# A change to a kernel

A Trainium2 kernel in Tile for eight cores. Each change is traced through the code before it is run; then its result is given, and at the end why.

## The inputs

From the reference program:

~~~python
D_MODEL = 1024
BATCH = 1
SEQ = 512
DEPTH = 2
DEC_BATCH = 1
DEC_SEQ = 1024
PAST_LEN = 128
HEAD_DIM = 64
A_HEADS = 8
A_KV_HEADS = 2
A_GROUP = A_HEADS // A_KV_HEADS
WINDOW = 128
BLOCK = 128
N_BUCKETS = 32
MAX_DIST = 128
B_HEADS = 4
B_NOPE = 64
B_ROPE = 32
B_V = 64
Q_RANK = 192
KV_RANK = 128
ROPE_THETA = 10000.0
Q_BLOCK = 128
C_HEADS = 4
GRID_W = 64
KH_MAX = 8
KW = 16
A_W = A_HEADS * HEAD_DIM
A_KV_W = A_KV_HEADS * HEAD_DIM
B_W = B_HEADS * B_V
C_W = C_HEADS * HEAD_DIM
MIX_W = A_W + B_W + C_W
IN_SIZES = (A_W, A_KV_W, A_KV_W, A_W,
            Q_RANK, KV_RANK, B_ROPE, B_W,
            C_W, C_W, C_W, C_W)
IN_W = sum(IN_SIZES)
DEEPNORM_ALPHA = (2 * DEPTH) ** 0.25
DEEPNORM_BETA = (8 * DEPTH) ** -0.25
LN_EPS = 1e-5
RMS_EPS = 1e-6
NEG = -1e30
kernel_name = 'hybrid_parallel_heads_encoder'
_drawn_inputs = setup_float32
def setup_float32(seed: int = 0) -> dict:
    key = jax.random.key(0)
    ks = jax.random.split(key, 20)
    f32 = jnp.float32
    nrm = lambda k, shape: jax.random.normal(k, shape, dtype=f32)
    col_scale = jnp.concatenate([
        jnp.full((n,), DEEPNORM_BETA if i in (2, 10) else 1.0, dtype=f32)
        for i, n in enumerate(IN_SIZES)])
    return {
        'x_prompt': nrm(ks[0], (BATCH, SEQ, D_MODEL)),
        'x_sample': nrm(ks[1], (DEC_BATCH, DEC_SEQ, D_MODEL)),
        'ln_in_g': 1.0 + 0.02 * nrm(ks[2], (D_MODEL,)),
        'ln_in_b': 0.02 * nrm(ks[3], (D_MODEL,)),
        't5_table': 0.1 * nrm(ks[4], (N_BUCKETS, A_HEADS)),
        'w_in': nrm(ks[5], (DEPTH, D_MODEL, IN_W)) * (D_MODEL ** -0.5) * col_scale,
        'w_uq': nrm(ks[6], (DEPTH, Q_RANK, B_HEADS * (B_NOPE + B_ROPE))) * (Q_RANK ** -0.5),
        'q_norm_g': 1.0 + 0.02 * nrm(ks[7], (DEPTH, Q_RANK)),
        'kv_norm_g': 1.0 + 0.02 * nrm(ks[8], (DEPTH, KV_RANK)),
        'w_uk': nrm(ks[9], (DEPTH, KV_RANK, B_HEADS * B_NOPE)) * (KV_RANK ** -0.5),
        'w_uv': nrm(ks[10], (DEPTH, KV_RANK, B_HEADS * B_V)) * (KV_RANK ** -0.5) * DEEPNORM_BETA,
        'sink': 0.5 * nrm(ks[11], (DEPTH, A_HEADS)),
        'rpb': 0.1 * nrm(ks[12], (DEPTH, C_HEADS, 2 * KH_MAX - 1, 2 * KW - 1)),
        'w_out': nrm(ks[13], (DEPTH, MIX_W, D_MODEL)) * (MIX_W ** -0.5) * DEEPNORM_BETA,
        'ln_g': 1.0 + 0.02 * nrm(ks[14], (DEPTH, D_MODEL)),
        'ln_b': 0.02 * nrm(ks[15], (DEPTH, D_MODEL)),
    }
def setup_float32(seed=0):
    import zlib
    import numpy as np
    out = dict(_drawn_inputs(seed))
    spreads = {}
    factors = {'ln_in_g': 2.79,
     'ln_in_b': 2.975,
     't5_table': 8.0,
     'w_uq': 7.892,
     'q_norm_g': 8.0,
     'kv_norm_g': 8.0,
     'w_uk': 8.0,
     'w_uv': 6.987,
     'sink': 64.0,
     'rpb': 8.0,
     'w_out': 3.045}
    for name, (base, spread) in spreads.items():
        noise = np.random.default_rng([zlib.crc32(name.encode()), seed]).standard_normal(out[name].shape)
        drawn = base * np.exp(spread * noise) if base else spread * noise
        out[name] = __import__('jax').numpy.asarray(drawn.astype(out[name].dtype))
    for name, factor in factors.items():
        out[name] = (out[name] * factor).astype(out[name].dtype)
    return out
def setup_inputs():
    return {k: jnp.asarray(v).astype(jnp.bfloat16) for k, v in setup_float32(0).items()}
~~~

## The kernel

This version passes the check below. Parts that the changes do not touch are left out, as marked.

~~~python
import math
import numpy as np
import concourse.bass as bass
from concourse import mybir
from concourse.libnrt import PhysicalAddress, get_dma_mask_from_physical, logical_to_physical_core_id
F32 = mybir.dt.float32
F16 = mybir.dt.float16
BF16 = mybir.dt.bfloat16
ALU = mybir.AluOpType
ACT = mybir.ActivationFunctionType
AX = mybir.AxisListType
NEG = -1e30
DEPTH = 2
ALPHA = (2 * DEPTH) ** 0.25
LN_EPS = 1e-5
RMS_EPS = 1e-6
SCALE_B = 96.0 ** -0.5
GROUPS = [list(range(8))]
TOK = (("s", 128, 0), ("p", 64, 128))
def input_shard_spec():
    ax = ("core_a", "core_b", "hbm")
    return {"x_prompt": (None, ax, None), "x_sample": (None, ax, None)}
def _bucket(rel):
    n = np.abs(rel)
    nf = np.maximum(n, 1).astype(np.float32)
    large = 8 + (np.log(nf / np.float32(8)) / np.float32(math.log(16.0)) * np.float32(8)).astype(np.int32)
    large = np.minimum(large, 15)
    return np.where(rel > 0, 16, 0) + np.where(n < 8, n, large)
def _consts():
    c = {}
# ... lines 31 to 51 left out
    for i in range(8):
        st = 2 * min(max(i - 2, 0), 3)
        for a in range(2):
            r = 2 * i + a
            r0 = min(max(r - 4, 0), 8)
            for j in range(10):
                rm[i, a, :, j, :] = out if r0 <= st + j < r0 + 8 else True
    c["maskC"] = rm.reshape(8, 128, 640)[:, ::-1] * np.float32(-NEG)
    mp = np.broadcast_to(out[None, ::-1, None, :], (2, 64, 8, 64)).reshape(128, 512)
    c["maskCp"] = mp * np.float32(-NEG)
    return c
def kernel(tc, ins, outs):
    import ml_dtypes
    nc = tc.nc
    cst = _consts()
    inl = lambda a, dt, n: nc.inline_tensor(np.ascontiguousarray(a.astype(dt)), name=n)
    bf = ml_dtypes.bfloat16
    d_t5oh = inl(cst["t5oh"], bf, "c_t5oh")
# ... lines 70 to 78 left out
    V, S, P, T = nc.vector, nc.scalar, nc.gpsimd, nc.tensor
    I32 = mybir.dt.int32
    RB = "R p f -> S p R f"
    with (
        tc.sbuf_pool(name="const", bufs=1) as cp,
        tc.sbuf_pool(name="small", bufs=2) as sp,
        tc.sbuf_pool(name="weights", bufs=1) as wpn,
        tc.sbuf_pool(name="work", bufs=1) as wp,
        tc.psum_pool(name="psS", bufs=2) as psS,
        tc.psum_pool(name="psM", bufs=2) as psM,
        tc.psum_pool(name="psT", bufs=2) as psT,
        tc.tile_pool(name="dram", bufs=1, space=bass.MemoryType.DRAM) as dp,
    ):
        def mm():
            return psM.tile([128, 512], F32, name="mm")
        def load(name, shape, dt, src, eng=nc.sync, pool=None, **kw):
            t = (pool or cp).tile(shape, dt, name=name, **kw)
            eng.dma_start(out=t[:], in_=src)
            return t
        xin = {}
        for n, m, _ in TOK:
            src = ins["x_sample" if n == "s" else "x_prompt"]
            xin[n] = load(f"xin_{n}", [m, 1024], BF16, src[0, :, :], pool=wp, tag={"s": "cvw", "p": "ckp"}[n])
        gb = wp.tile([54, 128], BF16, name="gb")
# ... lines 103 to 105 left out
        t5 = wp.tile([33, 8], BF16, name="t5")
# ... lines 107 to 119 left out
        def after(inst, dep):
            tc.add_manual_dep(inst.ins, dep.ins.name, mybir.DependencyInfo(mybir.DependencyClass.Sync, mybir.DependencyReason.DATA))
        chunks = {"kv": (512, 768), "ckv": (2144, 2656), "b": (1280, 1888), "q": (0, 512), "cq": (1888, 2144), "ag": (768, 1280), "cg": (2656, 2912)}
        def load_win(l, names, w, behind=None):
            wsrc = ins["w_in"][l, :, :].rearrange("(k p) c -> p k c", p=128)
            for nme in names:
                a, b = chunks[nme]
                t = wpn.tile([128, 8, b - a], BF16, name=f"w_{nme}")
                i = nc.sync.dma_start(out=t[:], in_=wsrc[:, :, a:b])
                if behind is not None:
                    after(i, behind)
                w[nme] = (t, a)
            return w
        def load_wout(l, behind):
            r = []
            for j, nme in enumerate(("q", "ag")):
                t = wpn.tile([128, 8, 512], BF16, name=f"w_{nme}")
                after(nc.sync.dma_start(out=t[:], in_=ins["w_out"][l, :, j * 512:(j + 1) * 512].rearrange("(k p) c -> p k c", p=128)), behind)
                r.append(t)
            return r
        win0 = load_win(0, ("b", "kv", "ckv"), {})
        rpn = wp.tile([24, 8, 64], BF16, name="rpn", tag="kw")
        V.memset(rpn[:], 0.0)
        nc.gpsimd.dma_start(out=rpn[4:19, :, 0:31], in_=ins["rpb"][:, :, :, :].rearrange("l h r c -> r (l h) c"))
        dC = dp.tile([8, 24, 64], BF16, name="dC")
        rope = load("rope", [128, 2, 192], F32, d_rope[bass.ds(pid, 1), :, :].rearrange("o p (z c) -> (o p) z c", z=2))
        wuqs = cp.tile([128, 2, 2, 384], BF16, name="wuq")
        nc.sync.dma_start(out=wuqs[:, 0, :, :], in_=ins["w_uq"][:, 0:128, :].rearrange("l p c -> p l c"))
        nc.sync.dma_start(out=wuqs[0:64, 1, :, :], in_=ins["w_uq"][:, 128:192, :].rearrange("l p c -> p l c"))
        wks = load("wuk", [128, 2, 256], BF16, ins["w_uk"][:, :, :].rearrange("l p c -> p l c"), nc.sync, wp)
        wuvs = load("wuv", [128, 2, 256], BF16, ins["w_uv"][:, :, :].rearrange("l p c -> p l c"), nc.sync)
        sk16 = load("sink", [128, 16], BF16, ins["sink"][:, :].rearrange("(o l) n -> o (l n)", o=1).to_broadcast([128, 16]), nc.sync)
        nc.sync.dma_start(out=dC[:, :, :].rearrange("a r c -> r a c"), in_=rpn[:])
        load_win(0, ("q", "cq"), win0)
        maskC_ = load("maskC", [128, 640], BF16, d_maskC[bass.ds(pid, 1), :, :].rearrange("o p c -> (o p) c"), pool=wp)
        maskC = maskC_[:]
        id32 = cp.tile([128, 128], F32, name="id32")
        V.tensor_copy(id32[:], idbf)
        id16 = cp.tile([128, 128], F16, name="id16")
        V.tensor_copy(id16[:], idbf)
        wuqr, wukd = [], []
        def permute_w(l):
            wr = cp.tile([128, 2, 2, 4, 32], BF16, name=f"wuqr{l}")
            for k, kk in ((0, 128), (1, 64)):
                wv_ = wuqs[0:kk, k, l, :].rearrange("p (h d) -> p h d", h=4)
                P.tensor_copy(wr[0:kk, k, 0, :, :], wv_[:, :, 64:96])
                P.tensor_copy(wr[0:kk, k, 1, :, 0:16], wv_[:, :, 80:96])
                P.tensor_copy(wr[0:kk, k, 1, :, 16:32], wv_[:, :, 64:80])
            wuqr.append(wr)
            wd = cp.tile([128, 4, 2, 64], BF16, name=f"wukd{l}")
            for e in range(2):
                P.tensor_copy(wd[:, :, e, :], wks[:, l, :].rearrange("p (h d) -> p h d", h=4))
            wukd.append(wd)
        ones = cp.tile([128, 128], F32, name="ones")
        v_ones = V.memset(ones[:], 1.0 / 1024)
        zero4 = cp.tile([128, 4], F32, name="zero4")
        V.memset(zero4[:], 0.0)
        ocol = {}
        for v in (192, 128):
            ocol[v] = cp.tile([128, 1], F32, name=f"ocol{v}")
            V.memset(ocol[v][:], 1.0 / v)
        def rsqrt(r, v, iv, av):
            c = 0.703952253
            V.tensor_single_scalar(iv, v.bitcast(I32), 1, op=ALU.logical_shift_right)
            V.tensor_scalar(r.bitcast(I32), iv, -1.0, float(0x5F1FFFF9), op0=ALU.mult, op1=ALU.add)
            for a, b, m in ((-c, 2.38924456 * c, 1), (-0.5, 1.5, 1)):
                V.tensor_tensor(av, r, r, op=ALU.mult)
                V.scalar_tensor_tensor(av, av, a, v, op0=ALU.mult, op1=ALU.mult)
                V.scalar_tensor_tensor(r, av, b, r, op0=ALU.add, op1=ALU.mult)
        def rsqrt_act(r, v):
            V.reciprocal(r, v)
            S.activation(r, r, ACT.Sqrt)
        def early_table(func, behind):
            d = sp.tile([128, 1], F32, name="dummy")
            after(S.activation(d[:], ones[:, 0:1], func), behind)
        def warm(n, dep):
            ps = mm()
            for i in range(n):
                after(T.matmul(ps[:, 0:128], idbf, pack[:, 0:128], start=True, stop=True), dep)
        def spread(ps_ap, colS, colP, p0):
            T.transpose(ps_ap[:, 0:128], colS.to_broadcast([128, 128]), id32[:])
            T.transpose(ps_ap[:, 128:192], colP[p0:p0 + 64, :].to_broadcast([64, 128]), id32[p0:p0 + 64, p0:p0 + 64])
        def colzero(ps):
            T.matmul(ps[:, 0:4], id32[:], zero4[:], start=True, stop=False)
        def colsum(ps, c, src, k, one, stop=False):
            T.matmul(ps[:, c:c + 1], src[0:k, 0:128], one[0:k, :], start=False, stop=False)
            T.matmul(ps[:, c + 1:c + 2], src[0:k, 64:192], one[0:k, :], start=False, stop=stop)
        gbT = cp.tile([128, 54], F32, name="gbT")
        x = cp.tile([128, 8, 192], F32, name="x")
        gcol = {-1: (0, 8), 0: (16, 32), 1: (24, 40)}
        xt = {}
        def new_x():
            xt["h"] = wp.tile([128, 8, 192], F16, name="xh")
            xt["l"] = wp.tile([128, 8, 192], F16, name="xl")
        def normalize(l, centred, R):
            g0, b0 = gcol[l]
            for j in range(4):
                t = wp.tile([128, 2, 192], F32, name="lnt", tag="tmp", bufs=3)
                V.tensor_tensor(t[:], centred(j, t), R[:, None, :].to_broadcast([128, 2, 192]), op=ALU.mult)
                for k in (2 * j, 2 * j + 1):
                    g, b = gbT[:, g0 + k:g0 + k + 1], gbT[:, b0 + k:b0 + k + 1]
                    S.activation(xt["h"][:, k, :], t[:, k % 2, :], ACT.Identity, scale=g, bias=b)
                    P.tensor_scalar(x[:, k, :], t[:, k % 2, :], g, b, op0=ALU.mult, op1=ALU.add)
            for j in range(4):
                sl = slice(2 * j, 2 * j + 2)
                V.tensor_tensor(xt["l"][:, sl, :], x[:, sl, :], xt["h"][:, sl, :], op=ALU.subtract)
        v5 = wp.tile([8, 1024], BF16, name="v5", tag="Q2")
        for i in range(2):
            ps = psM.tile([128, 512], F32, name="mm")
            T.matmul(ps[0:8, :], t5[:], t5oh[:, i * 512:(i + 1) * 512], start=True, stop=True)
            S.mul(v5[:, i * 512:(i + 1) * 512], ps[0:8, :], -1.0)
        d5 = dp.tile([8, 1024], BF16, name="d5")
        nc.sync.dma_start(out=d5[:, :], in_=v5[:])
        b5 = d5[:, :]
        early_table(ACT.Sqrt, v_ones)
        pts = psT.tile([128, 1024], BF16, name="tp")
        ptp = psT.tile([128, 1024], BF16, name="tp")
# ... lines 237 to 241 left out
        mv = sp.tile([128, 2, 2], F32, name="ln_mv")
        V.memset(mv[:], 1.0)
        for z, (n, m, _) in enumerate(TOK):
            st = sp.tile([128, 2, 6], F32, name="ln_st")
            for i in range(2):
                V.bn_stats(out=st[0:m, i, :], in_=xin[n][:, i * 512:(i + 1) * 512])
            V.bn_aggr(out=mv[0:m, z, :], in_=st[0:m, :, :].rearrange("p a b -> p (a b)"))
        V.tensor_copy(gbT[:, 0:16], ptp[:, 512:528])
        r4 = sp.tile([128, 2], F32, name="ln_r4")
        rv = sp.tile([128, 2], F32, name="ln_v2")
# ... lines 252 to 256 left out
        rn = wp.tile([128, 2, 192], F32, name="rn", tag="qrt")
        S.copy(rn[:], bc[:, 0:384].rearrange("p (z t) -> p z t", z=2))
        warm(28, v_add)
        new_x()
        def centred(j, t):
            for o, m, ps in ((0, 128, pts), (128, 64, ptp)):
                V.tensor_tensor(t[:, :, o:o + m], ps[:, 2 * j * m:(2 * j + 2) * m].rearrange("p (k t) -> p k t", k=2),
                                rn[:, 1:2, o:o + m].to_broadcast([128, 2, m]), op=ALU.subtract)
            return t[:]
        normalize(-1, centred, rn[:, 0, :])
        def late_consts():
            pt = psT.tile([128, 1024], BF16, name="tp")
            T.transpose(pt[:, 0:54], gb[:], idbf[0:54, 0:54])
            V.tensor_copy(gbT[:, 16:54], pt[:, 16:54])
            V.tensor_scalar_mul(gbT[:, 50:54], gbT[:, 50:54], SCALE_B)
        biasA = cp.tile([128, 8, 385], BF16, name="biasA")
        biasAp = cp.tile([128, 4, 321], BF16, name="biasAp")
        def skew(base, off, n_q, n_h, h_stride, n_k):
            return bass.AP(tensor=base.tensor, offset=base.offset + off, ap=[[1, n_q], [h_stride, n_h], [1, n_k]])
        bC = dC[:, :, :]
        def load_biasC(l):
            bc_ = cp.tile([128, 4, 640], BF16, name="biasC")
            bcp_ = cp.tile([128, 2, 512], BF16, name="biasCp")
            nc.sync.dma_start(out=bc_[:], in_=skew(bC, uP * 128 + (l * 6144 + 80), 128, 4, 1536, 640))
            for e in range(2):
                nc.sync.dma_start(out=bcp_[e * 64:(e + 1) * 64, :, :],
                                  in_=skew(bC, (11 - pid) * 64 + (l * 6144 + e * 1536 + 15 - 63), 64, 2, 3072, 512))
            return bc_, bcp_
        biasC, biasCp = load_biasC(0)
        load_win(0, ("cg", "ag"), win0)
        def masks_C(eng, behind=None):
            for b, m, n in ((biasC, maskC, 4), (biasCp, maskCp, 2)):
                for h in range(n):
                    i = eng.tensor_tensor(b[:, h, :], m, b[:, h, :], op=ALU.subtract)
                    if behind is not None:
                        after(i, behind)
        cnt = [0]
        def evac(out, in_):
            cnt[0] += 1
            (S.copy if cnt[0] % 3 else V.tensor_copy)(out, in_)
        for l in range(DEPTH):
            if l == 0:
                WD = win0
            else:
                WD = load_win(l, chunks, {}, qt_done)
            hp = l == 0
            xh, xl = xt["h"], xt["l"]
            def W(k, a, b):
                for t, c0 in WD.values():
                    if c0 <= a and b <= c0 + t.shape[2]:
                        return t[:, k, a - c0:b - c0]
                raise KeyError((a, b))
            permute_w(l)
            wb = WD["b"][0]
            wmix = wp.tile([128, 8, 128], BF16, name="wmix", tag="ckw")
            P.tensor_copy(wmix[:, :, 0:64], wb[:, :, 128:192])
            P.tensor_copy(wmix[:, :, 64:96], wb[:, :, 320:352])
            P.tensor_copy(wmix[:, :, 96:112], wb[:, :, 336:352])
            P.tensor_copy(wmix[:, :, 112:128], wb[:, :, 320:336])
            def projT(ps_ap, lhs_of_k, hl=False):
                for k in range(8):
                    i = T.matmul(ps_ap, lhs_of_k(k), xh[:, k, :], start=k == 0, stop=k == 7 and not hl)
                    if hl:
                        i = T.matmul(ps_ap, lhs_of_k(k), xl[:, k, :], start=False, stop=k == 7)
                return i
            snd1 = wp.tile([128, 960], F16, name="snd1")
            nv = 512 if hp else 256
            g1 = wp.tile([128, 8, 960], F16, name="g1")
            sndp = wp.tile([64, 384 + nv], F16, name="sndp")
            gp = wp.tile([128, 8, 384 + nv], F16, name="gp")
            snd2 = wp.tile([128, 1536 + nv], F16, name="snd2")
            g2 = wp.tile([128, 8, 1536 + nv], F16, name="g2")
            if l == 0:
                late_consts()
            pl = psS.tile([128, 1024], F32, name="S")
            pA, pB, pC = pl[:, 0:192], pl[:, 192:384], pl[:, 512:704]
            for i, xx in enumerate((xh, xl)):
                for k in range(8):
                    f, e = i == 0 and k == 0, i == 1 and k == 7
                    T.matmul(pC, W(k, 1472, 1600), xx[:, k, :], start=f, stop=e)
                    T.matmul(pA, W(k, 1280, 1408), xx[:, k, :], start=f, stop=False)
                    T.matmul(pB, wmix[:, k, :], xx[:, k, :], start=False, stop=e)
            sq = wp.tile([128, 3, 192], F32, name="sq3")
            cn = wp.tile([128, 3, 192], F32, name="cn", tag="og")
# ... lines 341 to 344 left out
            st = psT.tile([128, 512], F32, name="tp")
            colzero(st)
            colsum(st, 2, sq[:, 2, :], 128, ocol[128])
            colsum(st, 0, sq[:, 0, :], 128, ocol[192])
            colsum(st, 0, sq[:, 1, :], 64, ocol[192], True)
            vv = sp.tile([128, 4], F32, name="rms_v")
            V.tensor_scalar_add(vv[:], st[:, 0:4], RMS_EPS)
            rr = sp.tile([128, 4], F32, name="rms_r")
            ri = sp.tile([128, 4], I32, name="rs_i")
            ra = sp.tile([128, 4], F32, name="rs_a")
            X1 = snd2[:, 0:768].rearrange("p (h t) -> p h t", h=4)
            X2 = snd2[:, 768:1536].rearrange("p (h t) -> p h t", h=4)
            krt = wp.tile([128, 2, 192], F32, name="krt", tag="gtB")
            rsqrt(rr[:], vv[:], ri[:], ra[:])
            V.tensor_tensor(krt[64:96, 0, :], cn[64:96, 1, :], rope[64:96, 0, :], op=ALU.mult)
            V.tensor_tensor(krt[64:96, 1, :], cn[96:128, 1, :], rope[96:128, 1, :], op=ALU.mult)
            V.tensor_tensor(krt[64:96, 0, :], krt[64:96, 0, :], krt[64:96, 1, :], op=ALU.add)
            krb = krt[64:96, 0:1, :].to_broadcast([32, 4, 192])
            P.tensor_copy(X2[64:96, :, :], krb)
            kl1 = wp.tile([128, 192], F16, name="kl1", tag="qt")
            P.tensor_tensor(kl1[96:128, :], krt[64:96, 0, :], X2[64:96, 0, :], op=ALU.subtract)
            P.tensor_copy(X2[96:128, :, :], kl1[96:128, None, :].to_broadcast([32, 4, 192]))
            bc = psT.tile([128, 512], F32, name="tp")
            spread(bc[:, 192:384], rr[:, 2:3], rr[:, 3:4], 64)
            spread(bc[:, 0:192], rr[:, 0:1], rr[:, 1:2], 64)
            lc = lambda c: gbT[:, c + l:c + l + 1]
            ch = wp.tile([128, 3, 192], F16, name="ch")
            cl = wp.tile([128, 3, 192], F16, name="cl")
            V.scalar_tensor_tensor(cn[:, 2, :], cn[:, 2, :], lc(48), bc[:, 192:384], op0=ALU.mult, op1=ALU.mult)
            S.copy(ch[:, 2, :], cn[:, 2, :])
            V.tensor_tensor(cl[:, 2, :], cn[:, 2, :], ch[:, 2, :], op=ALU.subtract)
            V.scalar_tensor_tensor(cn[:, 0, :], cn[:, 0, :], lc(50), bc[:, 0:192], op0=ALU.mult, op1=ALU.mult)
            V.scalar_tensor_tensor(cn[0:64, 1, :], cn[0:64, 1, :], lc(52)[0:64, :], bc[0:64, 0:192], op0=ALU.mult, op1=ALU.mult)
            S.copy(ch[:, 0:2, :], cn[:, 0:2, :])
            V.tensor_tensor(cl[:, 0:2, :], cn[:, 0:2, :], ch[:, 0:2, :], op=ALU.subtract)
            ta = psS.tile([128, 2, 512], F32, name="S")
# ... lines 381 to 396 left out
            for h0 in (0, 2):
                ps = mm()
                for h in (h0, h0 + 1):
                    for j, c in enumerate((ch, cl)):
                        up = T.matmul(ps[:, (h - h0) * 192:(h - h0 + 1) * 192], wukd[l][:, h, :, :], c[:, 2, :], start=j == 0, stop=j == 1)
                if l == 0 and h0 == 0:
                    after(nc.sync.dma_start(out=biasA[:, :, 0:384], in_=skew(b5, uA * 128 + (256 - 127), 128, 8, 1024, 384)), up)
                    for e in range(2):
                        after(nc.sync.dma_start(out=biasAp[e * 64:(e + 1) * 64, :, 0:320], in_=skew(b5, uP * 64 + (256 - 63 + e * 1024), 64, 4, 2048, 320)), up)
                pv = ps[:, 0:384].rearrange("p (h t) -> p h t", h=2)
                S.copy(X1[:, h0:h0 + 2, :], pv)
                V.tensor_tensor(X2[0:64, h0:h0 + 2, :], pv[0:64], X1[0:64, h0:h0 + 2, :], op=ALU.subtract)
            for n, m, o in TOK:
                ps = mm()
                for j, c in enumerate((ch, cl)):
                    T.matmul(ps[0:m, 0:256], c[:, 2, o:o + m], wuvs[:, l, :], start=j == 0, stop=j == 1)
                dst = snd2[:, 1536:1536 + nv] if n == "s" else sndp[:, 384:384 + nv]
                S.copy(dst[:, 0:256], ps[0:m, 0:256])
                if hp:
# ... lines 416 to 421 left out
            def four(blocks):
                ps = psS.tile([128, 2, 512], F32, name="S")
                for i, (a, hl) in enumerate(blocks):
                    out = ps[:, i // 2, (i % 2) * 192:(i % 2) * 192 + 192]
                    projT(out, lambda k: W(k, a, a + 128), hl=hl)
                return ps[:, :, 0:384]
            aq = wp.tile([128, 4, 192], F16, name="aq")
            ps = psS.tile([128, 2, 512], F32, name="S")
# ... lines 430 to 437 left out
            gtA = wp.tile([128, 6, 192], F16, name="gtA")
            gtB = wp.tile([128, 2, 192], F32, name="gtB")
            def silu2(dst, ps, nz):
                th = wp.tile([128, 2, 384], F32, name="th", tag="sq3")
                S.activation(th[:, 0:nz, :], ps, ACT.Tanh, scale=0.5)
                V.scalar_tensor_tensor(dst, th[:, 0:nz, :], 1.0, ps, op0=ALU.add, op1=ALU.mult)
            cq = wp.tile([128, 2, 128], F16, name="cq")
            qbd = wp.tile([128, 2, 2, 64], F16, name="qbd")
# ... lines 446 to 452 left out
            Q1 = wp.tile([128, 4, 192], F16, name="Q1")
            Q2 = wp.tile([128, 4, 192], F16, name="Q2")
            kcs = [(0, 128, ch), (0, 128, cl), (1, 64, ch), (1, 64, cl)]
            ps = mm()
            for j in range(2):
                for i, (k, kk, c) in enumerate(kcs):
                    for e in range(2):
                        h = 2 * j + e
                        T.matmul(ps[e * 64:(e + 1) * 64, j * 192:(j + 1) * 192], wuqs[0:kk, k, l, h * 96:h * 96 + 64], c[0:kk, k, :], start=i == 0, stop=i == 3)
            pv = ps[:, 0:384].rearrange("p (j t) -> p j t", j=2)
            qt = wp.tile([128, 2, 192], F16, name="qt")
# ... lines 464 to 470 left out
            for z in range(2):
                for i, (k, kk, c) in enumerate(kcs):
                    T.matmul(ps[:, z * 192:(z + 1) * 192], wuqr[l][0:kk, k, z, :, :], c[0:kk, k, :], start=i == 0, stop=i == 3)
            qrt = wp.tile([128, 2, 192], F32, name="qrt")
            V.tensor_tensor(qrt[:], ps[:, 0:384].rearrange("p (z t) -> p z t", z=2), rope[:], op=ALU.mult)
            for h in range(4):
                sl = slice(32 * h, 32 * h + 32)
                V.tensor_tensor(Q2[64:96, h, :], qrt[sl, 0, :], qrt[sl, 1, :], op=ALU.add)
            P.tensor_copy(Q2[96:128, :, :], Q2[64:96, :, :])
            silu2(gtA[:, 0:4, :].rearrange("p (z b) t -> p z (b t)", z=2), four([(768 + 128 * i, False) for i in range(4)]), 2)
            silu2(gtB[:].rearrange("p b t -> p (b t)")[:, None, :], four([(1632, hp), (1760, hp)])[:, 0:1, :], 1)
            if l == 0:
                masks_C(V)
# ... lines 484 to 487 left out
            kw = wp.tile([128, 385], F16, name="kw")
            V.tensor_copy(kw[:, 0:384].rearrange("p (s t) -> p s t", s=3), g1[:, bass.ds(sA, 3), 0:128])
            V.memset(kw[:, 384:385], 0.0)
            vw = wp.tile([128, 3, 128], F16, name="vw")
            S.copy(vw[:], g1[:, bass.ds(sA, 3), 576:704])
            ckw = wp.tile([128, 2, 5, 128], F16, name="ckw")
            for b in range(2):
                S.copy(ckw[:, b, :, :], g1[:, bass.ds(sP, 5), 192 + b * 192:320 + b * 192])
            cvw = wp.tile([128, 5, 256], F16, name="cvw")
            P.tensor_copy(cvw[:], g1[:, bass.ds(sP, 5), 704:960])
            kwp = wp.tile([128, 321], F16, name="kwp")
            V.tensor_copy(kwp[:, 0:320].rearrange("p (s t) -> p s t", s=5), g1[:, bass.ds(sP, 5), 128:192])
            V.memset(kwp[:, 320:321], 0.0)
            ckp = wp.tile([128, 2, 8, 64], F16, name="ckp")
            for b in range(2):
                P.tensor_copy(ckp[:, b, :, :], g1[:, :, 192 + b * 192 + 128:192 + b * 192 + 192])
            vwp = wp.tile([128, 3, 128], F16, name="vwp", tag="qt")
            def move_p():
                for i in range(5):
                    V.tensor_copy(vwp[(i % 2) * 64:(i % 2) * 64 + 64, i // 2, :], gp[0:64, bass.ds(sP + i, 1), 0:128].rearrange("p o f -> p (o f)"))
                V.tensor_copy(gp[64:128, 0::2, 128:384 + nv], gp[0:64, 1::2, 128:384 + nv])
            og = wp.tile([128, 10, 192], F16, name="og")
            def prob(w):
                return wp.tile([128, 1024], F16, name="pr", bufs=3)
            turn = [0]
            def smax(ps_ap, bias_ap, nm, den, pr_ap, w):
                if bias_ap is not None:
                    turn[0] += 1
                    sc = wp.tile([128, 640], F32, name="sc", tag=("xh", "xl", "sq3")[turn[0] % 3])
                    V.tensor_tensor_reduce(out=sc[:, 0:w], in0=ps_ap, in1=bias_ap, scale=1.0, scalar=-NEG, op0=ALU.add, op1=ALU.min, accum_out=nm)
                    S.activation(pr_ap, sc[:, 0:w], ACT.Exp, bias=nm, scale=-1.0, accum_out=den)
                else:
                    V.tensor_reduce(out=nm, in_=ps_ap, axis=AX.X, op=ALU.max, negate=True)
                    S.activation(pr_ap, ps_ap, ACT.Exp, bias=nm, scale=1.0, accum_out=den)
            def scale_rows(a, den, eng=P):
                rd = sp.tile([128, 1], F32, name="rd", bufs=6)
                V.reciprocal(rd[:], den[:, 0:1])
                eng.tensor_scalar(a, a, rd[:], 0.5, op0=ALU.mult, op1=ALU.mult)
            def cols():
                return [sp.tile([128, 2], F32, name=k, bufs=6) for k in ("nm", "den")]
            def transposes(u, chunks_):
                pt = psT.tile([128, 1024], F16, name="tp")
                n = len(chunks_)
                for i, (a, b) in enumerate(chunks_):
                    T.transpose(pt[0:b - a, i * 128:(i + 1) * 128], u["pr"][:, a:b], id16[:])
                pT = wp.tile([128, 8, 128], F16, name="pT", bufs=3)
                full = [i for i, (a, b) in enumerate(chunks_) if b - a == 128]
                evac(pT[:, 0:len(full), :].rearrange("p c q -> p (c q)"), pt[:, 0:128 * len(full)])
                if len(full) < n:
                    evac(pT[0:64, n - 1, :], pt[0:64, 128 * (n - 1):128 * n])
                u["pT"] = pT
            acc = {}
            def done(po, c0, nb, sl):
                w = sl.stop - sl.start
                pv = po[:, 0:nb * w].rearrange("p (c t) -> p c t", c=nb)
                if c0 == 4:
                    t = wp.tile([128, 384], F32, name="tmp", bufs=3)
# ... lines 545 to 554 left out
            def a_unit(b):
                u = {}
                def s1():
                    u["ps"] = ps = psS.tile([128, 2, 512], F32, name="S")
                    for g in range(2):
                        T.matmul(ps[:, g, 0:385], aq[g * 64:(g + 1) * 64, b, sS], kw[g * 64:(g + 1) * 64, :], start=True, stop=True)
                def s2():
                    u["pr"] = pr = prob(0)
                    for g in range(2):
                        nm, den = cols()
                        smax(u["ps"][:, g, 0:385], biasA[:, g * 4 + b, :], nm[:, 0:1], den[:, 0:1], pr[:, g * 512:g * 512 + 385], 385)
                        scale_rows(pr[:, g * 512:g * 512 + 384], den)
                def s3():
                    transposes(u, [(g * 512 + i * 128, g * 512 + i * 128 + 128) for g in range(2) for i in range(3)])
# ... lines 569 to 583 left out
            def c_unit(h):
                u = {}
                e, b = h % 2, h // 2
                def s1():
                    u["ps"] = ps = psS.tile([128, 1024], F32, name="S")
                    q_ = cq[e * 64:e * 64 + 64, b, :]
                    T.matmul(ps[:, 0:512], q_, ckw[e * 64:e * 64 + 64, b, 0:4, :], start=True, stop=True)
                    T.matmul(ps[:, 512:640], q_, ckw[e * 64:e * 64 + 64, b, 4, :], start=True, stop=True)
                def s2():
                    nm, den = cols()
                    u["pr"] = pr = prob(0)
                    smax(u["ps"][:, 0:640], biasC[:, h, :], nm[:, 0:1], den[:, 0:1], pr[:, 0:640], 640)
                    scale_rows(pr[:, 0:640], den)
                def s3():
                    transposes(u, [(i * 128, i * 128 + 128) for i in range(5)])
# ... lines 599 to 612 left out
            def ap_unit(i_):
                u = {}
                g, t = i_ // 2, i_ % 2
                def s1():
                    u["ps"] = ps = psS.tile([128, 1024], F32, name="S")
                    for e in range(2):
                        T.matmul(ps[e * 64:(e + 1) * 64, 0:321], aq[g * 64:(g + 1) * 64, 2 * t + e, sQ], kwp[g * 64:(g + 1) * 64, :], start=True, stop=True)
                def s2():
                    nm, den = cols()
                    u["pr"] = pr = prob(0)
                    smax(u["ps"][:, 0:321], biasAp[:, i_, :], nm[:, 0:1], den[:, 0:1], pr[:, 0:321], 321)
                    scale_rows(pr[:, 0:320], den)
                def s3():
                    transposes(u, [(0, 128), (128, 256), (256, 320)])
                def s4():
                    if i_ == 0:
                        acc["Ap"] = mm()
                    po = acc["Ap"]
                    for i in range(3):
                        kk = 128 if i < 2 else 64
                        for e in range(2):
                            T.matmul(po[e * 64:(e + 1) * 64, i_ * 64:(i_ + 1) * 64], vwp[0:kk, i, g * 64:(g + 1) * 64],
                                     u["pT"][0:kk, i, e * 64:(e + 1) * 64], start=i == 0, stop=i == 2)
                    if i_ == 3:
                        done(po, 0, 4, sQ)
                return s1, s2, s3, s4
            def cp_unit(b):
                u = {}
                def s1():
                    u["ps"] = ps = psS.tile([128, 1024], F32, name="S")
                    T.matmul(ps[:, 0:512], qbd[:, b, :, :], ckp[:, b, :, :], start=True, stop=True)
                def s2():
                    nm, den = cols()
                    u["pr"] = pr = prob(0)
                    smax(u["ps"][:, 0:512], biasCp[:, b, :], nm[:, 0:1], den[:, 0:1], pr[:, 0:512], 512)
                    scale_rows(pr[:, 0:512], den)
                def s3():
                    transposes(u, [(i * 128, i * 128 + 128) for i in range(4)])
                def s4():
                    if b == 0:
                        acc["Cp"] = mm()
                    po = acc["Cp"]
                    for i in range(4):
                        for e in range(2):
                            h = 2 * b + e
                            T.matmul(po[e * 64:(e + 1) * 64, b * 64:(b + 1) * 64], gp[:, 2 * i, 128 + h * 64:192 + h * 64],
                                     u["pT"][:, i, e * 64:(e + 1) * 64], start=i == 0, stop=i == 3)
                    if b == 1:
                        done(po, 6, 2, sQ)
                return s1, s2, s3, s4
            nhl = 2 if hp else 1
            def b_unit(h):
                u = {}
                def s1():
                    u["ps"] = ps = psS.tile([128, 1024], F32, name="S")
                    for j, q_ in enumerate((Q1, Q2)):
                        for c in range(2):
                            T.matmul(ps[:, c * 512:(c + 1) * 512], q_[:, h, sS], g2[:, c * 4:c * 4 + 4, j * 768 + h * 192:j * 768 + h * 192 + 128], start=j == 0, stop=j == 1)
                def s2():
                    nm, den = cols()
                    u["pr"] = pr = prob(0)
                    smax(u["ps"][:], None, nm[:, 0:1], den[:, 0:1], pr[:], 1024)
                    scale_rows(pr[:], den, V)
                def s3():
                    transposes(u, [(i * 128, i * 128 + 128) for i in range(8)])
                def s4():
                    if h == 0:
                        acc["B"] = mm()
                    if h % 2 == 0:
                        acc["pT"] = u["pT"]
                        return
                    po = acc["B"]
                    for i in range(8):
                        for j in range(nhl):
                            for e, pT in enumerate((acc["pT"], u["pT"])):
                                hh = h - 1 + e
                                T.matmul(po[e * 64:(e + 1) * 64, (h // 2) * 128:(h // 2) * 128 + 128],
                                         g2[:, i, 1536 + j * 256 + hh * 64:1600 + j * 256 + hh * 64], pT[:, i, :],
                                         start=i == 0 and j == 0, stop=i == 7 and j == nhl - 1)
                    if h == 3:
                        done(po, 4, 2, sS)
                return s1, s2, s3, s4
            def bp_unit(t):
                u = {}
                def s1():
                    u["ps"] = ps = psS.tile([128, 1024], F32, name="S")
                    for j, q_ in enumerate((Q1, Q2)):
                        for e in range(2):
                            h = 2 * t + e
                            T.matmul(ps[e * 64:(e + 1) * 64, 0:512], q_[:, h, sQ], g2[:, :, j * 768 + h * 192 + 128:j * 768 + h * 192 + 192], start=j == 0, stop=j == 1)
                def s2():
                    nm, den = cols()
                    u["pr"] = pr = prob(0)
                    smax(u["ps"][:, 0:512], None, nm[:, 0:1], den[:, 0:1], pr[:, 0:512], 512)
                    scale_rows(pr[:, 0:512], den)
                def s3():
                    transposes(u, [(i * 128, i * 128 + 128) for i in range(4)])
                def s4():
                    if t == 0:
                        acc["Bp"] = mm()
                    po = acc["Bp"]
                    for i in range(4):
                        for j in range(nhl):
                            for e in range(2):
                                h = 2 * t + e
                                T.matmul(po[e * 64:(e + 1) * 64, t * 64:(t + 1) * 64], gp[:, 2 * i, 384 + j * 256 + h * 64:448 + j * 256 + h * 64],
                                         u["pT"][:, i, e * 64:(e + 1) * 64], start=i == 0 and j == 0, stop=i == 3 and j == nhl - 1)
                    if t == 1:
                        done(po, 4, 2, sQ)
                return s1, s2, s3, s4
            def run(units, fill={}):
                nu = len(units)
                for i in range(nu + 3):
                    if i < nu:
                        units[i][0]()
                    if 0 <= i - 2 < nu:
                        units[i - 2][2]()
                    if i < nu:
                        units[i][1]()
                    for f in fill.get(i, []):
                        f()
                    if 0 <= i - 3 < nu:
                        units[i - 3][3]()
            uA_, uC = [a_unit(b) for b in range(4)], [c_unit(h) for h in range(4)]
            uB, uBp = [b_unit(h) for h in range(4)], [bp_unit(t) for t in range(2)]
            uAp, uCp = [ap_unit(i) for i in range(4)], [cp_unit(b) for b in range(2)]
            sample = uB[0:2] + uC[0:2] + uB[2:4] + uC[2:4]
            prompt = uAp[0:2] + uBp[0:1] + uAp[2:4] + uBp[1:2] + uCp
            WO = load_wout(l, qt_done)
            if l == DEPTH - 1:
# ... lines 743 to 745 left out
                ida = wp.tile([128, 128], F32, name="ida", tag="wuk")
                V.tensor_scalar_mul(ida[:], id32[:], ALPHA)
                res = {}
                def project(n, m, o, tags):
                    st = sp.tile([128, 2, 6], F32, name="ln_st")
                    if n == "s":
                        pj = [psS.tile([128, 2, 512], F32, name="S")[:, 0, :] for j in range(2)]
                    else:
                        ps = psS.tile([128, 2, 512], F32, name="S")
                        pj = [ps[:, 0, :], ps[:, 1, :]]
                    for j in range(2):
                        for i in range(4):
                            T.matmul(pj[j][0:m, i * 128:(i + 1) * 128], x[:, j * 4 + i, o:o + m], ida[:], start=i == 0, stop=False)
                    for c0, c1 in ((0, 6), (6, 8)):
                        for j in range(2):
                            for c in range(c0, c1):
                                last = T.matmul(pj[j][0:m, :], og[:, c, o:o + m], WO[j][:, c, :], start=False, stop=c == 7)
                    for j in range(2):
                        V.bn_stats(out=st[0:m, j, :], in_=pj[j][0:m, :])
                    mv = sp.tile([128, 2], F32, name="ln_mv2")
                    V.bn_aggr(out=mv[0:m, :], in_=st[0:m, :, :].rearrange("p a b -> p (a b)"))
                    rr = sp.tile([128, 1], F32, name="ln_rr")
                    rv = sp.tile([128, 1], F32, name="ln_rv")
                    ri = sp.tile([128, 1], I32, name="ln_ri")
                    ra = sp.tile([128, 1], F32, name="ln_ra")
                    V.tensor_scalar_add(rv[0:m], mv[0:m, 1:2], LN_EPS)
                    if n == "s":
                        early_table(ACT.Sqrt, last)
                        rsqrt_act(rr[0:m], rv[0:m])
                    else:
                        rsqrt(rr[0:m], rv[0:m], ri[0:m], ra[0:m])
                    t = wpn.tile([m, 1024], F32, name="xtok", tag=tags[0])
                    out = wpn.tile([m, 1024], BF16, name="xo_" + n, tag=tags[1])
                    for j in range(2):
                        sl = slice(j * 512, (j + 1) * 512)
                        V.scalar_tensor_tensor(t[:, sl], pj[j][0:m, :], mv[0:m, 0:1], gl[0:m, sl], op0=ALU.subtract, op1=ALU.mult)
                        V.scalar_tensor_tensor(out[:, sl], t[:, sl], rr[0:m], bl[0:m, sl], op0=ALU.mult, op1=ALU.add)
                    res[n] = out
                def send(n, m, src, groups):
                    land = [pool.tile([m, q1 - q0 + 1, 1024], BF16, name=f"every_{n}{q0}", tag=tag) for q0, q1, pool, tag in groups]
                    out = outs[1 if n == "s" else 0][0, :, :].rearrange("(r p) f -> p r f", p=m)
                    parts = [slice(0, 512), slice(512, 1024)] if n == "s" else [slice(0, 1024)]
                    for h in parts:
                        nc.sync.dma_start(out=out[:, 0, h], in_=src[:, h], cond=pid == 0)
                    with tc.collective(replica_groups=GROUPS, shared_outs=[t[:] for t in land], sems=len(groups) * len(parts), stream="b" if n == "s" else None) as cc:
                        for arm in tc.SwitchCoreId([mybir.EngineType.Pool]):
                            rank = arm.logical % 8
                            phys = [logical_to_physical_core_id(arm.logical - rank + q, arm.node_id_4) for q in range(8)]
                            root = PhysicalAddress.from_phys(phys[0], node_id=arm.node_id_4)
                            masks = [get_dma_mask_from_physical(q, root.phys) for q in phys]
                            if rank == 0:
                                cc.wait_entry_barrier(synchronizes=[t[:] for t in land])
                            for sem, (h, (t, (q0, q1, _, _))) in zip(cc.sems, [(h, g) for h in parts for g in zip(land, groups)]):
                                if rank == 0:
                                    cc.wait_inc(sem, sum(k.bit_count() for k in masks[q0:q1 + 1]), acquire=[t[:, :, h]])
                                elif q0 <= rank <= q1:
                                    cc.remote_dma(t[:, rank - q0, h], src[:, h], remote_sem=sem, pid=root.pnc, routing_id=root.rid, dma_engine_mask=masks[rank])
                    for h in parts:
                        for t, (q0, q1, _, _) in zip(land, groups):
                            nc.sync.dma_start(out=out[:, q0:q1 + 1, h], in_=t[:, :, h], cond=pid == 0)
                run(uA_ + prompt + uB + uC, {4: [move_p], 15: [lambda: project("p", 64, 128, ("w_kv", "w_b"))]})
                send("p", 64, res["p"], ((1, 7, wp, "g1"),))
                project("s", 128, 0, ("w_ckv", "w_kv"))
                send("s", 128, res["s"], ((1, 2, wp, "snd2"), (4, 6, wp, "gp"), (3, 3, wp, "ckp"), (7, 7, wp, "Q2")))
                break
            run(uA_ + uAp + uC[0:2] + uB[0:2] + uC[2:4] + uB[2:4] + uBp + uCp, {5: [move_p]})
            if l == 0:
                biasC, biasCp = load_biasC(1)
            seq = [(0, 0), (1, 1), (2, 2), (3, 3), (4, 4), (5, 5), (8, 4), (9, 5), (6, 6), (7, 7)]
            sums = wp.tile([128, 384], F32, name="ln_s", tag="gtB")
            sqs = None
            for j in range(4):
                ps = mm()
                for i in range(2):
                    d = 2 * j + i
                    for q, (a, c) in enumerate(seq):
                        T.matmul(ps[:, i * 192:(i + 1) * 192], WO[d // 4][:, c, (d % 4) * 128:(d % 4) * 128 + 128], og[:, a, :], start=q == 0, stop=q == len(seq) - 1)
                xj = lambda j: x[:, 2 * j:2 * j + 2, :].rearrange("p c t -> p (c t)")
                yv = xj(j)
                y_ = V.scalar_tensor_tensor(yv, yv, ALPHA, ps[:, 0:384], op0=ALU.mult, op1=ALU.add)
                t = wp.tile([128, 384], F32, name="tmp", bufs=3)
                S.activation(t[:], yv, ACT.Square)
                if j == 0:
                    sqs = t
                    y_done = y_
                    early_table(ACT.Sqrt, y_)
                else:
                    V.tensor_tensor(sums[:], xj(0) if j == 1 else sums[:], yv, op=ALU.add)
                    V.tensor_tensor(sqs[:], sqs[:], t[:], op=ALU.add)
            st = psT.tile([128, 512], F32, name="tp")
            colzero(st)
            for c, a in ((0, sums), (2, sqs)):
                for i in range(2):
                    colsum(st, c, a[:, i * 192:(i + 1) * 192], 128, ones[:, 0:1], c == 2 and i == 1)
            mc = sp.tile([128, 2], F32, name="ln_mc")
            vc = sp.tile([128, 2], F32, name="ln_vc")
            rc = sp.tile([128, 2], F32, name="ln_rc")
            cp_mc = V.tensor_copy(mc[:], st[:, 0:2])
            V.tensor_tensor(vc[:], mc[:], mc[:], op=ALU.mult)
            V.scalar_tensor_tensor(vc[:], st[:, 2:4], LN_EPS, vc[:], op0=ALU.add, op1=ALU.subtract)
            rsqrt_act(rc[:], vc[:])
            bm = psT.tile([128, 512], F32, name="tp")
            spread(bm[:, 0:192], mc[:, 0:1], mc[:, 1:2], 64)
            br = mm()
            spread(br[:, 0:192], rc[:, 0:1], rc[:, 1:2], 64)
            mean = wp.tile([128, 192], F32, name="ln_mu", tag="gtA")
            S.copy(mean[:], bm[:, 0:192])
            for j in range(4):
                xv = x[:, 2 * j:2 * j + 2, :]
                (V if j < 2 else P).tensor_tensor(xv, xv, mean[:, None, :].to_broadcast([128, 2, 192]), op=ALU.subtract)
            warm(16, cp_mc)
            masks_C(P, y_done)
            new_x()
            normalize(l, lambda j, t: x[:, 2 * j:2 * j + 2, :], br[:, 0:192])
~~~

## The check

Each version is built for the chip and then run in the instruction-level simulator with its race detector on. The run must end, and the outputs must be finite and agree with the reference within bounds. A version can fail by a data race, a semaphore race, a deadlock, NaN or inf, wrong values, a read of memory that it has not written, or a refusal by the build. The simulator fills memory that was never written with NaN and refuses most reads of bytes that still belong to an earlier tile. Tile gives a tile its slot at its first write; tiles of one tag take their slots in the order in which the code first writes them, while other ready work may be reordered; a deadlock over slots is found when the kernel is built.

## Change 1, to the kernel above

~~~diff
--- before.py
+++ after.py
@@ -803,7 +803,7 @@
                     for h in parts:
                         for t, (q0, q1, _, _) in zip(land, groups):
                             nc.sync.dma_start(out=out[:, q0:q1 + 1, h], in_=t[:, :, h], cond=pid == 0)
-                run(uA_ + prompt + uB + uC, {4: [move_p], 15: [lambda: project("p", 64, 128, ("w_kv", "w_b"))]})
+                run(uA_ + uAp + uCp + uBp + uB + uC, {4: [move_p], 15: [lambda: project("p", 64, 128, ("w_kv", "w_b"))]})
                 send("p", 64, res["p"], ((1, 7, wp, "g1"),))
                 project("s", 128, 0, ("w_ckv", "w_kv"))
                 send("s", 128, res["s"], ((1, 2, wp, "snd2"), (4, 6, wp, "gp"), (3, 3, wp, "ckp"), (7, 7, wp, "Q2")))
~~~

### Trace

1. The diff has one hunk: the unit list given to `run` in the branch `l == DEPTH - 1`. `uA_ + prompt + uB + uC` becomes `uA_ + uAp + uCp + uBp + uB + uC`. The fill table `{4: [move_p], 15: [project p]}` is unchanged. No shape or tag changes. What moves is the order of first writes on `S`, `mm`, `tp`, `pr`, `pT` and `nm`/`den`/`rd`, and, among others, the reads of `gp`, `g2`, `ckp`, `kwp`, `Q1`, `Q2`, `biasCp`. `prompt` is left unused.

2. Indices. Old list: A 0-3, Ap0,Ap1 at 4-5, Bp0 at 6, Ap2,Ap3 at 7-8, Bp1 at 9, Cp at 10-11, B 12-15, C 16-19. New list: A 0-3, Ap 4-7, Cp 8-9, Bp 10-11, B 12-15, C 16-19. Both have 20 units, the same set, so nothing is dropped or run twice.

3. Does `project("p", ...)` at trip 15 see complete `og` columns? In trip i, `run` issues `units[i][0]`, `units[i-2][2]`, `units[i][1]`, the fills, then `units[i-3][3]`. At trip 14 the last stage of unit 11 is issued, which is now Bp1 with `if t == 1: done(po, 4, 2, sQ)`. Ap3 (unit 7) calls `done(po, 0, 4, sQ)` at trip 10, and Cp1 (unit 9) calls `done(po, 6, 2, sQ)` at trip 12. Columns 0-7 of the prompt are therefore produced before the fill at 15 in program order. The body of `done` and the gating lines are partly left out; the printed calls carry the column ranges. The margin is one trip, as it was with Cp1.

4. Is `move_p` before its consumers? It is issued at trip 4. The first read of `vwp` is Ap0's s4 at trip 7. The first read of `gp[:, 2 * i, 128 + ...]` on all 128 partitions is Cp0's s4 at trip 11, and Bp0 reads `384 + ...` at trip 13. All follow the writes `gp[64:128, 0::2, 128:384 + nv]`.

5. `mm` slots, two buffers. The old run had Ap and Bp open together from Bp0's s4 to Ap3's s4. The new sequence opens Ap at trip 7 and closes at 10, Cp opens at 11 and closes at 12, Bp opens at 13 and closes at 14, B opens at 15. At most one prompt accumulator is open, so a third tile never waits on one whose closing code lies later. `a_unit` and `c_unit` s4 are left out, but their positions are unchanged.

6. PSUM bits. The Trainium skill's PSUM page says a start matmul clears bits for its whole bank in the quadrants it writes. Within Cp, `i == 0` starts for `e = 0` and `e = 1` hit partitions 0-63 and 64-127, which are separate quadrants; the b=1 group starts after the b=0 group has finished its four matmuls. Bp has the same form, and Ap's four groups follow each other. Cleared bits on finished columns leave their data intact.

7. `sc` rotation. `turn` advances only when a bias is given: A takes 1-8, Ap 9-12, Cp 13-14, C 15-18. Bp and B take none. The tags `xh`, `xl`, `sq3` are used in the same order as before.

8. `S`, `pr`, `pT`. Each unit writes one `S`, read in its own s2, so two slots rotate. `project` takes an `S` after unit 15, and `project` depends only on units up to 11. Could `pT` with three slots lock? At trip 16, s3 of unit 14 precedes s4 of unit 13 while B0's `pT` is held: units 12, 13, 14 make three. The fourth, unit 15, is written at trip 17 after the release. B's place is unchanged.

9. `evac` picks its engine by `cnt[0] % 3`. Ap issues two evacuations and Cp or Bp one, so some copies change between ScalarE and VectorE. Both may read fp16 from PSUM and write SBUF, so each choice is legal.

10. Inputs read earlier: Cp0 s1 at trip 8 reads `ckp`, filled from `g1`; its s2 reads `biasCp`, reloaded by `load_biasC(1)` and masked by `masks_C(P, y_done)`, both in layer 0's tail. Bp reads `g2` later than before. The `send` landings on `gp`, `ckp`, `Q2`, `snd2` come after the whole run.

11. Weighing: no missing writer, no slot cycle and no altered arithmetic appears. The riskiest access is `project`'s read of `og` columns 4-5 for the prompt, closed by Bp1's `done(po, 4, 2, sQ)` at trip 14. The forecast is a pass.

Verdict before the run: it passes the check (chance of passing: 95 in 100).

### Result

The version passed the check.

## Why change 1 passed

A near version read memory that it had not written, or went out of bounds:

~~~text
concourse.bass_interp.WorkerFailure: Worker process crashed during simulation: 1 (exit code 1), 2 (exit code 1), 3 (exit code 1), 4 (exit code 1), 6 (exit code 1), 7 (exit code 1), 8 (exit code 1)
Worker 1 raised RuntimeError: Attempt to read data for sbuf tensor og_2102 (id: 289) accessed memory that's potentially conflicting with
- og_807 (line 515, id: 93)
(The other workers' errors are in this exception's `raised`, and on stderr.)
~~~

From that version to this one (the hunks that bear on the fault; 9 others are left out):

~~~diff
--- before.py
+++ after.py
@@ -810,5 +804,5 @@
                         for t, (q0, q1, _, _) in zip(land, groups):
                             nc.sync.dma_start(out=out[:, q0:q1 + 1, h], in_=t[:, :, h], cond=pid == 0)
-                run(uA_ + prompt + uB + uC, {4: [move_p], 13: [lambda: project("p", 64, 128, ("w_kv", "w_b"))]})
+                run(uA_ + uAp + uCp + uBp + uB + uC, {4: [move_p], 15: [lambda: project("p", 64, 128, ("w_kv", "w_b"))]})
                 send("p", 64, res["p"], ((1, 7, wp, "g1"),))
                 project("s", 128, 0, ("w_ckv", "w_kv"))
~~~

The easiest break is in the filled-in `project("p", 64, 128, ...)`, which reads `og[:, c, o:o + m]` for `c` 0 to 7. `run` issues a trip's fills before `units[i - 3][3]()`, so a fill at 15 sees last stages only up to unit 11.

In the new list Ap3 is unit 7, Cp1 unit 9 and Bp1 unit 11. Their calls `done(po, 0, 4, sQ)`, `done(po, 6, 2, sQ)` and `done(po, 4, 2, sQ)` come at trips 10, 12 and 14. The key `15` therefore keeps the order right.

The near version had `prompt` with key `13`. With `prompt` as the kernel above defines it, Cp1 was unit 11, so columns 6 and 7 came at trip 14, after `project` had been written. Tile orders a read only behind writes already traced, and the simulator refuses most reads of bytes that still belong to an earlier tile.

The message names `og_2102` against `og_807`, likely layer 1's and layer 0's `og`. `cn` shares tag `og` and covers 3 × 192 × 4 = 2304 bytes per partition. Column 6 starts at 6 × 384 = 2304, so columns 6 and 7 still belonged to the older `og`. That fits the message, which itself names no columns. The rule comes from the code's `run` order and from the message; the body of `done` is partly left out.

The trace in hindsight. The forecast was right. Step 3 decided it: it placed the fill before the same trip's last stage and put Bp1's `done` at trip 14, one trip ahead of key 15. One detail of step 5 is off: it has B open at trip 15, but B0's last stage only calls `mm()` and returns without a matmul. Tile gives the slot at the first write, which is in B1's last stage (unit 13) at trip 16, so the slot argument still stands. The unit indices, trips 7 to 14, `turn` values 1 to 18 and the three `pT` holders recount correctly. Step 3 rested on the left-out body of `done`, and step 5 on the left-out last stages of `a_unit` and `c_unit`. The pass settles the doubts about slot cycles and about the changed engines in `evac` for this simulator; a chip was not run. The trace named no second fault.

To carry over. When units of a software pipeline are reordered around a fill keyed to a trip number, recount the trip at which each producer's last stage is issued, including whether fills precede that stage within a trip. Every column the fill reads must already be written by code traced earlier.
